# A change to a kernel

A Trainium2 kernel in raw Bass. Each change is traced through the code before it is run; then its result is given, and at the end why.

## The inputs

From the reference program:

~~~python
D_MODEL = 1024
BATCH = 1
SEQ = 512
DEPTH = 1
HEAD_DIM = 64
HEADS_PER_GROUP = D_MODEL // 2 // HEAD_DIM
ATTN_PATTERN = ((128, 1), (512, 4), (2048, 16))
N_ATTN_GROUPS = len(ATTN_PATTERN)
ATTN_WIDTH = HEADS_PER_GROUP * HEAD_DIM
QKV_GROUP_WIDTH = N_ATTN_GROUPS * ATTN_WIDTH
BLK = 128
SSM_WIDTH = D_MODEL // 2
SSM_GROUP = 16
SSM_GROUPS = SSM_WIDTH // SSM_GROUP
SSM_STATE = 64
DT_MIN = 1e-3
DT_MAX = 1e-1
D_FF = ((8 * D_MODEL + 3 * 256 - 1) // (3 * 256)) * 256
EPS = 1e-6
IN_COLS = 3 * QKV_GROUP_WIDTH + SSM_WIDTH + 2 * D_MODEL
SPLIT_POINTS = (QKV_GROUP_WIDTH, 2 * QKV_GROUP_WIDTH, 3 * QKV_GROUP_WIDTH,
                3 * QKV_GROUP_WIDTH + SSM_WIDTH, 3 * QKV_GROUP_WIDTH + SSM_WIDTH + D_MODEL)
kernel_name = "hybrid_gated_dilated_attn_s5_swiglu"
_drawn_inputs = setup_inputs
def setup_inputs(seed: int = 0) -> dict:
    key = jax.random.key(seed)
    ks = jax.random.split(key, 24)
    f32 = jnp.float32
    def normal(k, shape, scale):
        return jax.random.normal(k, shape, f32) * scale
    n_idx = jnp.arange(SSM_STATE, dtype=f32)
    return {
        "x": normal(ks[0], (BATCH, SEQ, D_MODEL), 1.0),
        "g_mix": 1.0 + normal(ks[1], (DEPTH, D_MODEL), 0.02),
        "w_in": normal(ks[2], (DEPTH, D_MODEL, IN_COLS), D_MODEL ** -0.5),
        "g_q": 1.0 + normal(ks[3], (DEPTH, HEAD_DIM), 0.02),
        "g_k": 1.0 + normal(ks[4], (DEPTH, HEAD_DIM), 0.02),
        "w_attn_proj": normal(ks[5], (DEPTH, ATTN_WIDTH, D_MODEL), ATTN_WIDTH ** -0.5),
        "lambda_re": -0.5 + normal(ks[6], (DEPTH, SSM_GROUPS, SSM_STATE), 0.01),
        "lambda_im": math.pi * n_idx + normal(ks[7], (DEPTH, SSM_GROUPS, SSM_STATE), 0.01),
        "log_dt": jax.random.uniform(ks[8], (DEPTH, SSM_GROUPS), f32, math.log(DT_MIN), math.log(DT_MAX)),
        "b_re": normal(ks[9], (DEPTH, SSM_GROUPS, SSM_STATE, SSM_GROUP), (2 * SSM_GROUP) ** -0.5),
        "b_im": normal(ks[10], (DEPTH, SSM_GROUPS, SSM_STATE, SSM_GROUP), (2 * SSM_GROUP) ** -0.5),
        "c_re": normal(ks[11], (DEPTH, SSM_GROUPS, SSM_GROUP, SSM_STATE), (2 * SSM_STATE) ** -0.5),
        "c_im": normal(ks[12], (DEPTH, SSM_GROUPS, SSM_GROUP, SSM_STATE), (2 * SSM_STATE) ** -0.5),
        "d_skip": normal(ks[13], (DEPTH, SSM_WIDTH), 1.0),
        "w_glu_a": normal(ks[14], (DEPTH, SSM_WIDTH, D_MODEL), SSM_WIDTH ** -0.5),
        "w_glu_b": normal(ks[15], (DEPTH, SSM_WIDTH, D_MODEL), SSM_WIDTH ** -0.5),
        "w_out": normal(ks[16], (DEPTH, D_MODEL, D_MODEL), D_MODEL ** -0.5),
        "g_ffn": 1.0 + normal(ks[17], (DEPTH, D_MODEL), 0.02),
        "w_ffn_gate": normal(ks[18], (DEPTH, D_MODEL, D_FF), D_MODEL ** -0.5),
        "w_ffn_up": normal(ks[19], (DEPTH, D_MODEL, D_FF), D_MODEL ** -0.5),
        "w_ffn_down": normal(ks[20], (DEPTH, D_FF, D_MODEL), D_FF ** -0.5),
    }
def setup_inputs(seed=0):
    import zlib
    import numpy as np
    out = dict(_drawn_inputs(seed))
    spreads = {}
    factors = {'g_mix': 8.0,
     'g_q': 8.0,
     'g_k': 8.0,
     'lambda_re': 64.0,
     'lambda_im': 39.088,
     'log_dt': 39.408,
     'b_re': 55.128,
     'b_im': 56.256,
     'c_re': 55.448,
     'c_im': 55.392,
     'g_ffn': 3.942}
    for name, (base, spread) in spreads.items():
        noise = np.random.default_rng([zlib.crc32(name.encode()), seed]).standard_normal(out[name].shape)
        drawn = base * np.exp(spread * noise) if base else spread * noise
        out[name] = __import__('jax').numpy.asarray(drawn.astype(out[name].dtype))
    for name, factor in factors.items():
        out[name] = (out[name] * factor).astype(out[name].dtype)
    return out
~~~

## The kernel

This version passes the check below. Parts that the changes do not touch are left out, as marked.

~~~python
from contextlib import ExitStack
import numpy as np
import concourse.bass as bass
from concourse import mybir
F32 = mybir.dt.float32
F32R = mybir.dt.float32r
ALU = mybir.AluOpType
ACT = mybir.ActivationFunctionType
AX_X = mybir.AxisListType.X
P = 128
SEQ = 512
DM = 1024
TB = SEQ // P
KT = DM // P
HD = 64
NPAIR = 4
# ... lines 17 to 52 left out
def build(nc, t):
    with ExitStack() as ctx:
# ... lines 55 to 132 left out
        o_sum = sb(attn_stack, "o_sum", [P, NPAIR * 2, SEQ])
# ... lines 134 to 144 left out
        V_AT, V_STEP = 3072, 12544
        vt = [off(V_AT + b * V_STEP, 1536).rearrange("p (g n c) -> p g n c", g=3, n=TB) for b in range(2)]
# ... lines 147 to 166 left out
        sg = off(19456, 1024).rearrange("p (m t) -> p m t", m=2)
        y_out = off(4096, 4096).rearrange("p (k t) -> p k t", k=KT)
        hn = s_raw[:, 2 * FP:2 * FP + 8]
        t_raw = [s_raw[:, 2 * FP + 8 + 2 * n:2 * FP + 10 + 2 * n].rearrange("p m t -> p (m t)").rearrange("p (k t) -> p k t", k=4)
                 for n in range(4)]
        wx = [wx_t[:, n] for n in range(2)]
        s1_f, s2_f = ([off(23552 + 1024 * n + 512 * p, 512) for p in range(2)] for n in range(2))
        s3_f, s4_f = off(25600, 512), off(26112, 512)
        c_out = off(4096, 2048).rearrange("p (b g t) -> p b g t", b=4, g=2)
        p1_f, u2_f, u3_f, u4_f = (off(6144 + 512 * n, 512) for n in range(4))
        ps = ctx.enter_context(nc.psum_tensor("ps", [P, 8, 512], F32))
        z_d = nc.dram_tensor("z_d", (9, SEQ, AW), F32, kind="Internal").ap()
        u_d = nc.dram_tensor("u_d", (NG * CH, CL, NC), F32, kind="Internal").ap()
        k_d = nc.dram_tensor("k_d", (NG, CH, CL * CH), F32, kind="Internal").ap()
        y_d = nc.dram_tensor("y_d", (NG * CH, CL, NC), F32, kind="Internal").ap()
        o_d = nc.dram_tensor("o_d", (SEQ, 4 * NPAIR), F32, kind="Internal").ap()
        w_d = nc.dram_tensor("w_d", (2, 2 * NPAIR, SEQ), F32, kind="Internal").ap()
        raw_landed = [sem(f"raw_landed{s}") for s in range(WRAW)]
        w_hi_done, w_lo_done = sem("w_hi_done"), sem("w_lo_done")
        gemm_steps = sem("gemm_steps")
        act_evac, dve_evac = sem("act_evac"), sem("dve_evac")
        misc_act, misc_dve = sem("misc_act"), sem("misc_dve")
        params_in = sem("params_in")
        xt_loaded = [sem(f"xt_loaded{n}") for n in range(TB + 1)]
        raw_first, w_hi_first, w_lo_first = sem("raw_first"), sem("w_hi_first"), sem("w_lo_first")
        gains_in, ident_in = sem("gains_in"), sem("ident_in")
        sq_done, sq_sum, norm_sums, norm_eps, norm_done = (
            sem("sq_done"), sem("sq_sum"), sem("norm_sums"), sem("norm_eps"), sem("norm_done"))
        norm_spread = sem("norm_spread")
        z_root, z_newton = sem("z_root"), sem("z_newton")
        zt_k_in, yT_in = sem("zt_k_in"), sem("yT_in")
        act_tab, dve_tab, pool_tab = sem("act_tab"), sem("dve_tab"), sem("pool_tab")
        table_prods = sem("table_prods")
        hT_hi_done, hT_lo_done = sem("hT_hi_done"), sem("hT_lo_done")
        h2_hi_done, h2_lo_done, x1_squared, x1_added, x1_sums, norm2_eps, norm2_done, norm2_spread = (
            sem("h2_hi_done"), sem("h2_lo_done"), sem("x1_squared"), sem("x1_added"), sem("x1_sums"), sem("norm2_eps"),
            sem("norm2_done"), sem("norm2_spread"))
        ffn_evac, silu_done = sem("ffn_evac"), sem("silu_done")
        u_stored, uc_loaded = sem("u_stored"), sem("uc_loaded")
        last_z_stored = sem("last_z_stored")
        z_stored, z_sq, z_sum, z_scaled, z_step = sem("z_stored"), sem("z_sq"), sem("z_sum"), sem("z_scaled"), sem("z_step")
        w1_filled, kall_done, kall_out = sem("w1_filled"), sem("kall_done"), sem("kall_out")
        k_stored, toep_in, xst_zeroed = sem("k_stored"), sem("toep_in"), sem("xst_zeroed")
        s_done, scan_step, xst_done, y_done = sem("s_done"), sem("scan_step"), sem("xst_done"), sem("y_done")
        y_stored, yT_hi_done, yT_lo_done = sem("y_stored"), sem("yT_hi_done"), sem("yT_lo_done")
        zt_qk_in, zt_v_in = sem("zt_qk_in"), sem("zt_v_in")
        qk_turned, scores_done, prob_done, prob_turned, o_done = (
            sem("qk_turned"), sem("scores_done"), sem("prob_done"), sem("prob_turned"), sem("o_done"))
        stats_done, stats_out, stats_in = sem("stats_done"), sem("stats_out"), sem("stats_in")
        cmb_dve, cmb_act, shares_done, shares_turned, shares_flat_done, shares_stored, spread_used, a_done, aT_hi_done, aT_lo_done = (
            sem("cmb_dve"), sem("cmb_act"), sem("shares_done"), sem("shares_turned"), sem("shares_flat_done"), sem("shares_stored"),
            sem("spread_used"), sem("a_done"),
            sem("aT_hi_done"), sem("aT_lo_done"))
        shares_spread = [sem(f"shares_spread{i}") for i in range(NPAIR)]
        glu_done, mix_mul, mix_done, mix_hi_done, mix_lo_done = (
            sem("glu_done"), sem("mix_mul"), sem("mix_done"), sem("mix_hi_done"), sem("mix_lo_done"))
        x1_in = sem("x1_in")
        hn_done, t_done, b_hi_done, b_lo_done = sem("hn_done"), sem("t_done"), sem("b_hi_done"), sem("b_lo_done")
        sum_done, op_hi_done, op_lo_done, op_used = sem("sum_done"), sem("op_hi_done"), sem("op_lo_done"), sem("op_used")
        p1_copied, c_steps, c_silu = sem("p1_copied"), sem("c_steps"), sem("c_silu")
        s_raw_done, s_hi_done, s_lo_done = sem("mid_done"), sem("mid_hi_done"), sem("mid_lo_done")
        down_done, out_done, out_stored = sem("down_done"), sem("out_done"), sem("out_stored")
        MA_C, MA_W1, MA_K, MA_Y = 1, 5, 6, 10
        MD_W1, MD_S = 4, 5
        MA_PAIR, MD_PAIR = 11, 15
        MA_ATT, MD_ATT = MA_Y + NPAIR * MA_PAIR, MD_S + NPAIR * MD_PAIR
# ... lines 233 to 241 stand in the diff
        AE_GLU, DE_GLU = AE_G + 8, DE_G + 8
        DE_MIX = DE_GLU + 8
        DE_OUT = DE_MIX + 8
        BANK = (4, 5, 6, 0, 1, 2, 3)
        C_U2, C_U3, C_21, C_U4, C_22, C_11, C_12 = range(1, 8)
        BANK_READ = (0, C_U2, C_U3, C_21, C_22, C_11, C_12)
        TILE_OF = {0: 0, 3: 2, 5: 2}
        SUM_OF = {4: 1, 1: 2, 2: 3, 6: 4}
        def unit(f, p):
            return 2 * (f - FP) + p
        def op_at(i, r):
            if i >= 3:
                return (w_hi, w_lo)[r][:, (i - 3) // 2, (i - 3) % 2 * 512:(i - 3) % 2 * 512 + 512]
            return wx[r][:, i * 512:(i + 1) * 512]
        def partner(i, r):
            if i < 3:
                at = (hT_hi, hT_lo)[r][:, 2 + 2 * i:4 + 2 * i]
            else:
                at = (h2_hi, h2_lo)[r][:, 2 * (i - 3):2 * (i - 3) + 2]
            return at.rearrange("p m t -> p (m t)").rearrange("p (k t) -> p k t", k=4)
        def partner_raw(i):
            if i in (0, 5, 6):
                k, t0 = {0: (0, 0), 5: (4, 0), 6: (4, 256)}[i]
                return hn[:, k:k + 4, t0:t0 + 256]
            return t_raw[{1: 1, 2: 2, 3: 3, 4: 0}[i]]
        def op_raw(i, p):
            if i in TILE_OF:
                half = 512 if i == 3 else 0
                return w_raw[:, p + TILE_OF[i], half:half + 512]
            return {1: s2_f[p], 2: s3_f, 4: s1_f[p], 6: s4_f}[i]
        def tile_landed(f, j):
            return 64 * (f - FP) + 8 * W_DOWN + (64 if j else 48)
        def wait_apart(eng, *waits):
            values = [eng.to_reg(value) for _, value in waits]
            eng.wait_ge(params_in, PARAMS)
            for (s, _), value in zip(waits, values):
                eng.wait_ge(s, value)
        def store_z(eng, sec, par):
            eng.dma_start(z_d[bass.ds(sec, 1)].rearrange("s (m p) c -> p (s m) c", p=P),
                          zs[:, bass.ds(par, 1)].rearrange("p b m c -> p (b m) c")).then_inc(z_stored, 16)
        TAB = {}
        ctx.enter_context(nc.allow_non_contiguous_dma(reason="small parameters"))
        block = ctx.enter_context(nc.Block())
        def in_cols(cc):
            return lambda j, h: t["w_in"][bass.ds((2 * j + h) * P, P), bass.ds(cc * 512, 512)]
        def cols(w, c):
            return lambda j, h: w[(2 * j + h) * P:(2 * j + h + 1) * P, c * 512:(c + 1) * 512]
        @block.sync
        def _(sp):
            def load(w, j, src, slot=None):
                if not (isinstance(w, int) and w < WRAW):
                    sp.wait_ge(w_lo_done, w - WRAW + 1)
                for h in range(2):
                    sp.dma_start(w_raw[:, j % WRAW, h * 512:(h + 1) * 512], src(j, h)).then_inc(raw_landed[j % WRAW], 16)
            for n, (k, k_end) in enumerate(X_PIECES):
                if n == 1:
                    sp.dma_start(small[:, 0:SMALL - 1], t["small"]).then_inc(gains_in, 16)
                if n == 3:
                    sp.wait_ge(raw_landed[0], 16)
                if n == 4:
                    load(W_V0 + 2, 2, in_cols(6))
                sp.dma_start(xt[:, k:k_end], t["xt"][:, k:k_end]).then_inc(xt_loaded[n], 16)
            load(W_V0 + 3, 3, in_cols(6))
            pin = lambda dst, src: sp.dma_start(dst, src).then_inc(params_in, 16)
            pin(states[:, LR:DT + 1, :].rearrange("p n q -> p (n q)"), t["poles"])
# ... lines 307 to 335 left out
            def load_rows(sec, dst, i, done):
                src = z_d[sec][:, bass.ds(i * P, P)]
# ... lines 338 to 347 left out
            def load_values(i):
                for g in range(3):
                    load_rows(6 + g, late[:, bass.ds((i % 2) * V_STEP + (V_AT + g * 512), 512)], i, zt_v_in)
# ... lines 351 to 357 left out
            with sp.Fori(1, NPAIR) as i:
# ... lines 359 to 362 left out
                sp.wait_ge(o_done, 4 * i - 3)
# ... lines 364 to 381 left out
            with sp.Fori(0, FP) as f:
                for j in range(4):
                    sp.wait_ge(w_lo_done, W_FFN - WRAW + 1 + j + 4 * f)
                    for h, name in enumerate(("w_ffn_gate", "w_ffn_up")):
                        sp.dma_start(w_raw[:, j, h * 512:(h + 1) * 512].rearrange("p (k c) -> p k c", k=2),
                                     t[name][2 * j * P:(2 * j + 2) * P, bass.ds(f * 256, 256)]
                                     .rearrange("(k p) c -> p k c", p=P)).then_inc(raw_landed[j], 16)
            def blocks(f, j):
                for g, name in enumerate(("w_ffn_gate", "w_ffn_up")):
                    for h in range(2):
                        sp.dma_start(w_raw[:, j].rearrange("p (m h g c) -> p m h g c", m=2, h=2, g=2)[:, :, h, g],
                                     t[name][(2 * j + h) * P:(2 * j + h + 1) * P, bass.ds(f * 256, 256)]
# ... lines 394 to 404 left out
            def down(j, row):
                for h in range(2):
                    sp.dma_start(w_raw[:, j, h * 512:(h + 1) * 512],
                                 t["w_ffn_down"][bass.ds(row * P, P), h * 512:(h + 1) * 512]).then_inc(raw_landed[j], 16)
# ... lines 409 to 580 left out
        def _(act):
# ... lines 582 to 630 left out
            def z_squares(c):
# ... lines 632 to 635 left out
                zc = zs[:, bass.ds(c % 2, 1)].rearrange("p b m c -> p (b m c)")
# ... lines 637 to 643 left out
            def z_chunk(w0, c, first):
# ... lines 645 to 656 left out
                for m in (0, 2):
                    evac_rows(zs[:, bass.ds(c % 2, 1), m].rearrange("p b c -> p (b c)"), m, w0 + 4 * c + 3)
# ... lines 659 to 685 left out
            with act.Fori(0, NPAIR // 2) as i2:
                for b in range(2):
# ... lines 688 to 692 left out
                    for u in range(9):
                        if u < 8:
                            act.wait_ge(misc_dve, MD_S + md_scores(u) + MD_PAIR * i)
# ... lines 696 to 705 left out
                        if u == 5:
                            act.wait_ge(yT_in, 32)
                            nc.scalar.activation(yT_hi[:, bass.ds(i, 1)].rearrange("p m (c i) -> p (m c) i", i=CL),
                                                 yT_raw[:, bass.ds(i, 1)].rearrange("p m (i c) -> p (m c) i", i=CL),
                                                 ACT.Copy).then_inc(yT_hi_done, 1)
                        if u >= 1:
# ... lines 712 to 714 left out
                            if v >= 4:
                                act.wait_ge(o_done, 4 * i + v // 2 - 1)
# ... lines 717 to 719 left out
                    for m in range(4):
                        g = gate[:, bass.ds(i * 4 + m, 1)].rearrange("p b c -> p (b c)")
# ... lines 722 to 739 left out
            for i in range(NPAIR):
                for h in range(2):
                    act.dma_start(shares[h * HD:(h + 1) * HD, i],
                                  w_d[:, 2 * i + h].unsqueeze(0).to_broadcast([HD, 2, SEQ])).then_inc(shares_spread[i], 16)
# ... lines 744 to 789 left out
            def op_hi(f, p, i, first=False):
# ... lines 791 to 793 left out
                elif i >= 3:
# ... lines 795 to 817 left out
            def mid_hi(row, j, q):
                act.wait_ge(gemm_steps, 4 * (W_DOWN + j - 1) + 4 * q)
                nc.scalar.activation(hT_hi[:, j % 2], s_raw[:, bass.ds(row, 1)].rearrange("p b c -> p (b c)"),
# ... lines 821 to 867 left out
        def _(dve):
# ... lines 869 to 909 left out
            tab(V.tensor_scalar(gqk[:, 2:3], gqk[:, 2:3], HD ** -0.5, None, ALU.mult))
# ... lines 911 to 962 left out
            def z_sums(c):
                dve.wait_ge(z_sq, c + 1)
                V.tensor_reduce(z_ss, zsq[:, 0:2048].rearrange("p (g e) -> p g e", e=HD), AX_X, ALU.add).then_inc(z_step, 1)
                dve.wait_ge(z_step, 2 * c + 1)
                V.tensor_scalar(z_ss, z_ss, 1.0 / HD, EPS, ALU.mult, ALU.add).then_inc(z_step, 1)
                dve.wait_ge(z_step, 2 * c + 2)
                V.reciprocal(z_r, z_ss).then_inc(z_sum, 1)
            def z_scale(c):
                zh = zs[:, bass.ds(c % 2, 1)].rearrange("p b m (g e) -> p (b m g) e", e=HD)
# ... lines 972 to 980 left out
                V.tensor_tensor(zh, zh, z_r.unsqueeze(2).to_broadcast([P, 32, HD]), ALU.mult).then_inc(z_scaled, 1)
            def z_chunk(c, first=False, also=(), tables=(0, 0, 0, 0)):
# ... lines 983 to 998 left out
                for step in also[1:2]:
                    step()
                dve.wait_ge(z_stored, 16 * c + 16)
                for m in (1, 3):
                    evac_rows(zs[:, bass.ds(c % 2, 1), m].rearrange("p b c -> p (b c)"), m, W_QK + 4 * c + 3)
            z_chunk(0, True, tables=(2, 1, 2, 1))
            z_chunk(1, tables=(2, 0, 0, 1))
            dve.wait_ge(uc_loaded, 16 * CL)
            for f in (1, 3, 5, 7):
                dve.wait_ge(w1_filled, f + 1)
                V.tensor_copy(w1T[:, f // 4, f % 4 * 4:f % 4 * 4 + 4].rearrange("p q x -> p (q x)"),
                              ps[:, 4 + f % 4]).then_inc(misc_dve, 1)
            dve.wait_ge(dve_tab, n_tab[0] + 1)
            dve.wait_ge(misc_act, MA_K)
            kd = kall[:, :, 0:CH]
            V.tensor_tensor(kd, kd, dadd, ALU.add).then_inc(kall_out, 1)
            with dve.Fori(2, 4) as c:
                z_chunk(c)
            n_scan = [0]
            def scan(ins, sync=True):
                n_scan[0] += 1
                ins.then_inc(scan_step, 1)
                if sync:
                    dve.wait_ge(scan_step, n_scan[0])
            s_re = ps[:, 4:6, :].rearrange("p b x -> p (b x)")
            s_im = ps[:, 6:8, :].rearrange("p b x -> p (b x)")
            r_re, r_im = rot_f[:, 0:1024], rot_f[:, 1024:2048]
            tmp = kall_f
            zr, zi, yr, yi = turned
            grid = lambda a: a.rearrange("p (q c) -> p q c", q=NPR)
            cut_c = lambda a: grid(a)[:, :, 0:NC - 1]
            def to_states(r, half_step, op):
                for h in range(2):
                    rows = slice(64 * h, 64 * h + 64)
                    ins = V.tensor_tensor(xst[rows, r, :, h, 1:NC], cut_c(turned[r])[rows], cut_c(tmp)[rows], op)
                    if r == 0 or h == 0:
                        half_step(ins)
                    else:
                        ins.then_inc(xst_done, 1)
            def turn_re():
                dve.wait_ge(s_done, 1)
                dve.wait_ge(pool_tab, TAB["all"])
                dve.wait_ge(k_stored, 64)
                scan(V.tensor_tensor(zr, s_re, r_re, ALU.mult), False)
                scan(V.tensor_tensor(tmp, s_im, r_im, ALU.mult))
                scan(V.tensor_tensor(zr, zr, tmp, ALU.add))
            def turn_im():
                scan(V.tensor_tensor(zi, s_im, r_re, ALU.mult), False)
                V.tensor_tensor(tmp, s_re, r_im, ALU.mult).then_inc(misc_dve, 1)
                dve.wait_ge(misc_dve, MD_S)
                dve.wait_ge(scan_step, n_scan[0])
                scan(V.tensor_tensor(zi, zi, tmp, ALU.subtract))
            def scan_re():
                scan(V.tensor_tensor_scan(yr, m8row_f, zr, 0.0, ALU.mult, ALU.add))
            def scan_im():
                scan(V.tensor_tensor_scan(yi, m8row_f, zi, 0.0, ALU.mult, ALU.add))
            def back_re():
                dve.wait_ge(xst_zeroed, 1)
                scan(V.tensor_tensor(cut_c(zr), cut_c(yr), cut_c(r_re), ALU.mult), False)
                scan(V.tensor_tensor(cut_c(tmp), cut_c(yi), cut_c(r_im), ALU.mult))
                to_states(0, scan, ALU.subtract)
            def back_im():
                scan(V.tensor_tensor(cut_c(zi), cut_c(yi), cut_c(r_re), ALU.mult), False)
                scan(V.tensor_tensor(cut_c(tmp), cut_c(yr), cut_c(r_im), ALU.mult))
                to_states(1, scan, ALU.add)
            z_chunk(4, also=(turn_re, turn_im))
# ... lines 1065 to 1073 stand in the diff
                                norm_all[:, :], ALU.mult).then_inc(dve_evac, 1)
            with dve.Fori(0, NPAIR // 2) as i2:
                for b in range(2):
                    i = i2 * 2 + b
                    lo(W_GATE + 1 + 4 * i, 1)
                    for g in range(3):
                        dve.wait_ge(qk_turned, 6 * i + g + 4)
                        V.tensor_copy(kT[:, g], ps[:, 4 + (3 + g) % 4]).then_inc(misc_dve, 1)
                    for u in range(10):
                        if u < 8:
                            n, h = u // 2, u % 2
                            wait_apart(dve, (scores_done, 8 * i + u + 1),
                                       *([(prob_done, 8 * i + u - 1)] if u >= 2 else []))
                            k0 = 0 if n else P
                            V.tensor_tensor_reduce(negs[:, u % 2, k0:256], ps[:, 4 + u % 2, k0:256], masks[:, k0:256],
                                                   -1.0, 3.0e38, ALU.add, ALU.min, ost[b][:, 0, n, h, 0:1])
                            V.tensor_tensor_reduce(negs[:, u % 2, 256:512], ps[:, 4 + u % 2, 256:512], masks[:, 256:512],
                                                   -1.0, 3.0e38, ALU.add, ALU.min, ost[b][:, 1, n, h, 0:1]
                                                   ).then_inc(misc_dve, 1)
                        if u == 6:
                            wait_apart(dve, (yT_hi_done, i + 1))
                            V.tensor_tensor(yT_lo[:, bass.ds(i, 1)].rearrange("p m (c i) -> p (m c) i", i=CL),
# ... lines 1096 to 1105 stand in the diff
                        if u in (1, 4, 7):
                            lo(W_GATE + u // 3 + 2 + 4 * i, u // 3 + 2)
                        if u == 8:
                            for m in range(3):
                                gate_out(i, m)
                    gate_out(i, 3)
            n_cmb = [0]
            def step(ins, sync=True):
                n_cmb[0] += 1
                ins.then_inc(cmb_dve, 1)
                if sync:
                    dve.wait_ge(cmb_dve, n_cmb[0])
            stat = lambda s, e: (stats_nat, stats[:, 0])[1 - s].rearrange("p n (g e) -> p n g e", e=2)[:, :, :, e]
            def combine():
                dve.wait_ge(stats_in, 16)
                step(V.tensor_tensor(cmb[:, 2, 0], stat(0, 0), stat(1, 0), ALU.min))
                for s in range(2):
                    step(V.tensor_tensor(cmb[:, 0, s], cmb[:, 2, 0], stat(s, 0), ALU.subtract), s == 1)
                dve.wait_ge(cmb_act, 1)
                for s in range(2):
                    step(V.tensor_tensor(cmb[:, 3, s], cmb[:, 1, s], stat(s, 1), ALU.mult), s == 1)
                step(V.tensor_tensor(cmb[:, 2, 0], cmb[:, 3, 0], cmb[:, 3, 1], ALU.add))
                step(V.reciprocal(cmb[:, 2, 1], cmb[:, 2, 0]))
                for s in range(2):
                    ins = V.tensor_tensor(shares_nat.rearrange("p (s g n) -> p s n g", s=2, n=TB)[:, s], cmb[:, 1, s], cmb[:, 2, 1], ALU.mult)
                ins.then_inc(shares_done, 1)
            def combined(i):
                dve.wait_ge(shares_spread[i], 32)
                V.tensor_tensor(a_raw[:, i], o_sum[:, 2 * i], shares[:, i, 0], ALU.mult)
                V.tensor_tensor(a_tmp[:, i], o_sum[:, 2 * i + 1], shares[:, i, 1], ALU.mult).then_inc(spread_used, 1)
                dve.wait_ge(spread_used, i + 1)
                V.tensor_tensor(a_raw[:, i], a_raw[:, i], a_tmp[:, i], ALU.add).then_inc(a_done, 1)
            def gated(c, w):
                for m in range(4):
                    dve.wait_ge(gemm_steps, 4 * (w + 3) + m + 1)
                    dve.wait_ge(act_evac, AE_G + 4 * c + m + 1)
                    V.tensor_tensor(sgb[:, m], sgb[:, m], ps[:, m], ALU.mult).then_inc(dve_evac, 1)
            w = W_MIX
            for j in range(1, 4):
                lo(w + j, w + j)
            combine()
            lo(w + 4, w + 4)
            gated(0, w)
            w += 4
            lo(w + 1, w + 1)
            lo(w + 2, w + 2)
            for i in range(2):
                combined(i)
            lo(w + 3, w + 3)
            for i in range(2, NPAIR):
                combined(i)
            lo(w + 4, w + 4)
            for k in range(4):
                dve.wait_ge(aT_hi_done, k + 1)
                V.tensor_tensor(aT_lo[:, k], a_raw[:, k], aT_hi[:, k].bitcast(F32), ALU.subtract
                                ).then_inc(aT_lo_done, 1)
            gated(1, w)
            w += 4
            for c in range(2):
                lo(w + 1, w + 1)
                lo(w + 2, w + 2)
                for m in range(4):
                    dve.wait_ge(gemm_steps, 4 * (w + 1) + m + 1)
                    ga = gate[:, 4 * c + m]
                    V.tensor_tensor(ga, ga, ps[:, m], ALU.mult).then_inc(dve_evac, 1)
                    dve.wait_ge(dve_evac, DE_GLU + 4 * c + m + 1)
# ... lines 1172 to 1201 left out
            def columns_out(f):
                for m in range(4):
                    dve.wait_ge(gemm_steps, 4 * (W_FFN + 3) + m + 1 + 16 * f)
                    out = sg[:, m] if m < 2 else s_raw[:, bass.ds(f * 2 + m - 2, 1)].rearrange("p b c -> p (b c)")
                    V.tensor_tensor(out, ps[:, m], norm_all[:, :], ALU.mult).then_inc(ffn_evac, 1)
            def gated(f):
                for m in range(2):
                    dve.wait_ge(silu_done, 2 * f + m + 1)
                    dve.wait_ge(ffn_evac, 4 * f + m + 3)
                    s_at = s_raw[:, bass.ds(f * 2 + m, 1)].rearrange("p b c -> p (b c)")
# ... lines 1212 to 1243 left out
            def merge_of(f, i):
# ... lines 1245 to 1247 left out
                elif i == 2:
                    merged(f, C_U3, u3_f, 2, u2_f, needs=C_U2)
                elif i == 3:
                    dve.wait_ge(s_raw_done, 2 * f)
                    merged(f, C_21, blk(2), 3, u3_f, ALU.subtract, needs=C_U3)
                elif i == 4:
                    merged(f, C_U4, u4_f, 4, u2_f)
                    merged(f, C_22, blk(3), 4, u3_f)
                elif i == 5:
                    merged(f, C_11, blk(0), 5, p1_f)
                elif i == 6:
                    merged(f, C_12, blk(1), 6, u4_f, needs=C_U4)
            def gated_up(f):
                dve.wait_ge(c_silu, f - (FP - 1))
                V.tensor_tensor(s_raw[:, bass.ds(2 * f, 2)].rearrange("p m (t x) -> p (m t) x", t=2), c_out[:, :, 0], c_out[:, :, 1],
# ... lines 1263 to 1272 left out
            def mid_lo(row, j):
                dve.wait_ge(s_hi_done, row + 1)
                V.tensor_tensor(hT_lo[:, j % 2], s_raw[:, bass.ds(row, 1)].rearrange("p b c -> p (b c)"),
# ... lines 1276 to 1335 left out
        def _(pe):
            T = nc.tensor
            def products(w, j, first, last, operands, bank_free, ready=None, bank0=0):
                for m in range(4):
# ... lines 1340 to 1345 left out
                    for h in range(2):
                        for k, (a, b) in enumerate(((0, 0), (1, 0), (0, 1))):
                            lhsT, rhs = operands(m, h, (w_hi, w_lo)[b][:, j % WSPL, h * 512:(h + 1) * 512], a)
                            ins = T.matmul(ps[:, bank0 + m], lhsT, rhs, start=first and h == 0 and k == 0,
# ... lines 1350 to 1374 left out
            for _ in range(WARM):
                T.matmul(ps[:, 7, 0:P], ones[:, :], ones[:, :], start=True, stop=True)
            for h in range(2):
                for k, (a, b) in enumerate(((0, 0), (1, 0), (0, 1))):
# ... lines 1379 to 1381 left out
                    elif k == 1:
# ... lines 1383 to 1385 left out
                    for m in range(4):
                        ins = T.matmul(ps[:, m], h_acts[a][:, h, m * P:(m + 1) * P], (w_hi, w_lo)[b][:, 0, h * 512:(h + 1) * 512],
# ... lines 1388 to 1397 left out
            for n in range(TB):
                ins = T.matmul(ps[:, 6, 2 * n:2 * n + 2], sq[:, n * P:(n + 1) * P], ones[:, 0:2], start=True, stop=True)
# ... lines 1400 to 1409 left out
            for n in range(TB):
                ins = T.matmul(ps[:, 7, n * P:(n + 1) * P], norm_row[:, n:n + 1].to_broadcast([P, P]), ident[:, :],
# ... lines 1412 to 1425 left out
            for f in range(8):
                if f >= 4:
                    pe.wait_ge(misc_act if f % 2 == 0 else misc_dve, (MA_C if f % 2 == 0 else 0) + (f - 4) // 2 + 1)
                for x in range(4):
                    ins = T.transpose(ps[:, 4 + f % 4, x * P:(x + 1) * P],
# ... lines 1431 to 1433 left out
            for q in range(NPR):
                for r in range(2):
                    ins = T.matmul(ps[32 * (q % 4):32 * (q % 4) + 32, 4, q // 4 * P:(q // 4 + 1) * P],
# ... lines 1437 to 1440 left out
                run(columns(W_QK + 4 * c, 4, by_token, h_acts, alternating(AE_U + 2 + 2 * c, DE_U + 2 + 2 * c)))
            pe.wait_ge(uc_loaded, 16 * CL)
            pe.wait_ge(misc_act, MA_K)
            pe.wait_ge(misc_dve, MD_W1)
            for r in range(2):
                for q in range(NPR):
                    for h in range(2):
                        ins = T.matmul(ps[64 * h:64 * h + 64, 4 + 2 * r + q // 8, q % 8 * NC:(q % 8 + 1) * NC],
                                       w1T[:, r, q, 64 * h:64 * h + 64], uc[:, 2 * q + h], start=True, stop=True)
            ins.then_inc(s_done, 1)
            with pe.Fori(4, 7) as c:
                run(columns(W_QK + 4 * c, 4, by_token, h_acts, alternating(AE_U + 2 + 2 * c, DE_U + 2 + 2 * c)))
            pe.wait_ge(xst_done, 1)
            pe.wait_ge(toep_in, 16 * CL)
            def y_at(q, h):
                return (4 + h, q * NC) if q < 8 else (4 + q // 4, (q % 4 * 2 + h) * NC)
            def from_kernel(q):
                for h in range(2):
                    bank, at = y_at(q, h)
                    for c in range(2):
                        ins = T.matmul(ps[64 * c:64 * c + 64, bank, at:at + NC], toep[:, 2 * q + h, 64 * c:64 * c + 64],
                                       uc[:, 2 * q + h], start=False, stop=True, skip_group_check=True)
                return ins
            def out_rows(r, q):
                return ca[:, r, q, 1:CL + 1].rearrange("p k c -> p (k c)")
            for b in (2, 3):
                for q in range(4 * b - 8, 4 * b - 4):
                    for r in range(2):
                        for c in range(2):
                            for h in range(2):
                                T.matmul(ps[64 * c:64 * c + 64, 4 + h, q * NC:(q + 1) * NC],
                                         out_rows(r, q)[64 * h:64 * h + 64, 64 * c:64 * c + 64],
                                         xst[64 * h:64 * h + 64, r, q, h], start=r == 0 and q == 0,
                                         stop=r == 1, skip_group_check=True)
                for q in range(4 * b, 4 * b + 4):
                    at = q % 4 * 2 * NC
                    for r in range(2):
                        T.matmul(ps[:, 4 + b, at:at + 2 * NC], out_rows(r, q), xst[:, r, q].rearrange("p h c -> p (h c)"),
                                 start=r == 0 and q % 4 == 0, stop=r == 1, skip_group_check=True)
            for q in range(NPR):
                ins = from_kernel(q)
                if q in (7, 11, 15):
                    ins.then_inc(y_done, 1)
            def scores(i, n):
                heads = (slice(0, 64), slice(64, 128))
                k0 = 0 if n else P
                q = slice(n * P, (n + 1) * P)
                for h in range(2):
                    if n:
                        pe.wait_ge(misc_dve, MD_S + md_scores(2 * n - 2 + h) + MD_PAIR * i)
                    T.matmul(ps[:, 4 + h, k0:256], qT[heads[h], 0, q], kT[heads[h], 0, n * P - P + k0:n * P + P],
                             start=True, stop=True)
                for g in (1, 2):
                    for h in range(2):
                        ins = T.matmul(ps[:, 4 + h, (g + 1) * P:(g + 2) * P], qT[heads[h], g, q], kT[heads[h], g, q],
                                       start=True, stop=True)
                        if g == 2:
                            ins.then_inc(scores_done, 1)
            def turn_prob(i, u):
                pe.wait_ge(prob_done, 8 * i + u + 1)
                if u:
                    pe.wait_ge(misc_act, MA_Y + ma_probT(u - 1) + MA_PAIR * i)
                for x in range(0 if u // 2 else 1, 4):
                    ins = T.transpose(ps[:, 6, x * P:(x + 1) * P], prob[:, u % 2, x * P:(x + 1) * P], ident[:, :])
                ins.then_inc(prob_turned, 1)
            def values(i, n, b):
# ... lines 1507 to 1519 stand in the diff
            pe.wait_ge(act_evac, AE_Z)
            pe.wait_ge(dve_evac, DE_Z)
            with pe.Fori(0, NPAIR // 2) as i2:
                for b in range(2):
                    i = i2 * 2 + b
                    pe.wait_ge(zt_qk_in, 16 * 10 * i + 16 * 10)
                    pe.wait_ge(misc_dve, MD_S + md_scores(7) - MD_PAIR + MD_PAIR * i)
                    def gate_bank_free(m):
                        pe.wait_ge(dve_evac, DE_Z - 3 + m + 4 * i)
                    gates = columns(W_GATE + 4 * i, 4, by_feature, h_acts, gate_bank_free)
                    for s in range(6):
                        if s < 3:
                            pe.wait_ge(misc_act, MA_Y + (-3, -2, 0)[s] + MA_PAIR * i)
                        if s == 3:
                            pe.wait_ge(misc_dve, MD_S + MD_PAIR * i)
                        if s == 4:
                            for _ in range(4):
                                next(gates)
                            pe.wait_ge(zt_k_in, 16 * 8 * i + 16 * 8)
                        if s >= 4:
                            pe.wait_ge(misc_act, MA_Y + s - 3 + MA_PAIR * i)
                        for n in range(TB):
                            ins = T.transpose(ps[:, 4 + s % 4, n * P:(n + 1) * P], zt[:, s, n], ident[:, :])
                        ins.then_inc(qk_turned, 1)
                    next(gates)
                    pe.wait_ge(misc_act, MA_Y + 3 + MA_PAIR * i)
                    pe.wait_ge(misc_dve, MD_S + 3 + MD_PAIR * i)
                    for u in range(10):
                        if u < 8 and u % 2 == 0:
                            scores(i, u // 2)
                        for _ in range((1, 1, 1, 2, 1, 1, 2, 1, 0, 1)[u]):
# ... lines 1551 to 1558 stand in the diff
                return lambda m: pe.wait_ge(dve_evac, d0 + m + 1)
            pe.wait_ge(yT_lo_done, 4)
            w = W_MIX
            run(columns(w, 2, by_feature, y_acts, by_dve(DE_G - 4)))
            products_b = columns(w + 2, 2, by_feature, y_acts, by_act(AE_G))
            for _ in range(5):
                next(products_b)
            pe.wait_ge(shares_done, 1)
            pe.wait_ge(misc_act, MA_ATT)
            pe.wait_ge(misc_dve, MD_ATT)
            T.transpose(ps[0:64, 4, 0:P], shares_nat, ident[:, :]).then_inc(shares_turned, 1)
            run(products_b)
            run(columns(w + 4, 2, by_feature, y_acts, by_dve(DE_G)))
            run(columns(w + 6, 2, by_feature, y_acts, by_act(AE_G + 4)))
            for c in range(2):
                run(columns(w + 8 + 2 * c, 2, by_feature, a_acts, by_dve(DE_G + 4 + 4 * c), split_rows(aT_lo_done, 0)))
            for c in range(2):
                run(columns(W_OUT + 4 * c, 4, by_feature, h_acts, by_dve(DE_GLU + 4) if c == 0 else lambda m: None,
                            split_rows(mix_lo_done, 0), 4 * c))
            def ffn(f, j):
                w = W_FFN + j + 4 * f
                pe.wait_ge(w_lo_done, w + 1)
                for m in range(4):
                    if j == 0:
                        if isinstance(f, int):
                            pe.wait_ge(dve_evac, DE_MIX + m + 1)
                        else:
                            pe.wait_ge(ffn_evac, 4 * f - 3 + m)
                    if isinstance(f, int) and m == 0:
                        pe.wait_ge(h2_lo_done, 2 * j + 2)
                    for h in range(2):
                        for k, (a, b) in enumerate(((0, 0), (1, 0), (0, 1))):
                            at_w = m // 2 * 512 + h * 256 + m % 2 * P
                            ins = T.matmul(ps[:, m], (w_hi, w_lo)[b][:, j % WSPL, at_w:at_w + P],
                                           (h2_hi, h2_lo)[a][:, 2 * j + h, :], start=j == 0 and h == 0 and k == 0,
                                           stop=j == 3 and h == 1 and k == 2)
                    ins.then_inc(gemm_steps, 1)
            ffn(0, 0)
            ffn(0, 1)
            pe.wait_ge(x1_added, KT - 1)
            pe.wait_ge(dve_evac, DE_OUT)
            for n in range(TB):
                ins = T.matmul(ps[:, 4, 2 * n:2 * n + 2], x1_sq[:, 0, n * P:(n + 1) * P], ones[:, 0:2], start=True, stop=True)
            ins.then_inc(x1_sums, 1)
            ffn(0, 2)
            pe.wait_ge(norm2_done, 1)
            for n in range(TB):
                ins = T.matmul(ps[:, 5, n * P:(n + 1) * P], norm_row[:, n:n + 1].to_broadcast([P, P]), ident[:, :],
                               start=True, stop=True)
            ins.then_inc(norm2_spread, 1)
            ffn(0, 3)
            with pe.Fori(1, FP) as f:
                for j in range(4):
                    ffn(f, j)
            def seven(f, first=False):
                for p in range(2):
                    for i in range(7):
                        pe.wait_ge(op_lo_done, 7 * unit(f, p) + i + 1)
                        if first and p == 0:
                            pe.wait_ge(b_lo_done, i + 1)
                            if i == 3:
                                pe.wait_ge(ffn_evac, 4 * FP)
                        elif p == 0 and i == 0:
                            pe.wait_ge(p1_copied, f - FP)
                        elif p == 0:
                            pe.wait_ge(c_steps, 7 * (f - FP) - 7 + BANK_READ[i])
                        for g in range(2):
                            for h in range(2):
                                for k, (a, b) in enumerate(((0, 0), (1, 0), (0, 1))):
                                    ins = T.matmul(ps[:, BANK[i], g * 256:g * 256 + 256],
# ... lines 1629 to 1636 left out
            def down(w, j, row, first, last):
                pe.wait_ge(w_lo_done, w + 1)
                pe.wait_ge(s_lo_done, row + 1)
                for x, m in enumerate((7, 4, 5, 6, 0, 1, 2, 3) if first else range(KT)):
                    if first and m == BANK[0]:
                        pe.wait_ge(p1_copied, FB - FP)
                    elif first and m != 7:
                        pe.wait_ge(c_steps, 7 * (FB - 1 - FP) + BANK_READ[BANK.index(m)])
                    for k, (a, b) in enumerate(((0, 0), (1, 0), (0, 1))):
                        ins = T.matmul(ps[:, m], (w_hi, w_lo)[b][:, j % WSPL, m * P:(m + 1) * P], h_acts[a][:, j % 2, :],
# ... lines 1647 to 1649 left out
                    elif x % 2:
# ... lines 1651 to 1663 left out
def parameters(p):
# ... lines 1665 to 1667 left out
    by_tile = lambda a: a[0].reshape(KT, P).T
    log_dt = np.repeat(p["log_dt"][0].reshape(NPR, 2).T, 64, axis=0)
    eye16 = np.tile(np.eye(CH, dtype=np.float32), (P // CH, 1))
    gains = [np.tile(p[name].reshape(HD, 1), (2, 1)) for name in ("g_q", "g_k")]
    x_rows = p["x"][0].T.reshape(KT, P, SEQ).transpose(1, 0, 2)
    return {"xt": x_rows, "poles": np.concatenate([by_state(p["lambda_re"]), by_state(p["lambda_im"]), log_dt], axis=1),
            "bc": np.concatenate([c_tile(p["c_re"]), c_tile(p["c_im"]), b_tile(p["b_re"]), b_tile(p["b_im"])], axis=1),
            "small": np.concatenate([by_tile(p["g_mix"]), by_tile(p["g_ffn"]), eye16, p["d_skip"][0].reshape(4, P).T, *gains],
                                    axis=1)}
def kernel(**inputs):
# ... lines 1678 to 1692 left out
    return np.ascontiguousarray(r.results[0]["out_0"].T)[None]
~~~

## The check

Each version is built for the chip and then run in the instruction-level simulator with its race detector on. The run must end, and the outputs must be finite and agree with the reference within bounds. A version can fail by a data race, a semaphore race, a deadlock, NaN or inf, wrong values, a read of memory that it has not written, or a refusal by the build. The simulator fills memory that was never written with NaN and refuses most reads of bytes that still belong to an earlier tile. The race detector takes semaphore waits and drains, with what follows from them, as order. Queue order serves between TensorE's matmuls and transposes, except in the row-tile case below; on another engine it does not order a compute instruction's write after an earlier compute instruction's read, whatever the distance. It also counts as data races, when nothing orders them, two engines on one PSUM bank and 32-partition quadrant, reads included; two matmuls from different row tiles of one tiling mode into one bank and quadrant; and two Pool instructions in which different Q7 cores both read or both write the same 16 partitions, the cores being counted from each operand's start partition. A wait on an engine's compute instruction covers its earlier compute instructions. Most reads of SBUF or PSUM bytes last written under another tensor's name are refused, padding included.

## Change 1, to the kernel above

~~~diff
--- before.py
+++ after.py
@@ -233,9 +233,9 @@
         def ma_probT(u):
             return 3 + u + 1
         def md_scores(u):
-            return 3 + u + 1 + max(0, (u - 2) // 2)
+            return 3 + u + 1
         def md_out(n):
-            return 3 + min(8, 2 * n + 4) + n + 1
+            return 3 + 8 + n + 1
         AE_U, DE_U = 0, 4
         AE_Z, DE_Z = AE_U + 18, DE_U + 18
         AE_G, DE_G = AE_Z + 16, DE_Z + 16
@@ -1065,9 +1065,9 @@
             z_chunk(5, also=(scan_re, scan_im))
             z_chunk(6, also=(back_re, lambda: None, back_im))
             def add_o(i, n):
-                V.tensor_copy(o_sum[:, bass.ds(2 * i, 1), n * P:(n + 1) * P].rearrange("p b t -> p (b t)"), ps[:, 7, 0:P])
+                V.tensor_copy(o_sum[:, bass.ds(2 * i, 1), n * P:(n + 1) * P].rearrange("p b t -> p (b t)"), ps[:, 7, n % 2 * 256:n % 2 * 256 + P])
                 V.tensor_copy(o_sum[:, bass.ds(2 * i + 1, 1)].rearrange("p o (x y b) -> p (o b) y x", y=4, b=4)[:, n],
-                              ps[:, 7, P:2 * P].rearrange("p (y x) -> p y x", y=4)).then_inc(misc_dve, 1)
+                              ps[:, 7, n % 2 * 256 + P:n % 2 * 256 + 2 * P].rearrange("p (y x) -> p y x", y=4)).then_inc(misc_dve, 1)
             def gate_out(i, m):
                 dve.wait_ge(gemm_steps, 4 * (W_GATE + 3) + m + 1 + 16 * i)
                 V.tensor_tensor(gate[:, bass.ds(i * 4 + m, 1)].rearrange("p b c -> p (b c)"), ps[:, m],
@@ -1096,10 +1096,10 @@
                                             yT_raw[:, bass.ds(i, 1)].rearrange("p m (i c) -> p (m c) i", i=CL),
                                             yT_hi[:, bass.ds(i, 1)].bitcast(F32).rearrange("p m (c i) -> p (m c) i", i=CL),
                                             ALU.subtract).then_inc(yT_lo_done, 1)
-                        if u >= 3 and u % 2:
-                            n = (u - 3) // 2
-                            dve.wait_ge(o_done, 4 * i + n + 1)
-                            add_o(i, n)
+                        if u in (7, 9):
+                            for n in (u - 7, u - 6):
+                                dve.wait_ge(o_done, 4 * i + n + 1)
+                                add_o(i, n)
                         if u == 9:
                             V.tensor_copy(stats.rearrange("p s n c -> p (s n) c")[:, :, bass.ds(4 * i, 4)],
                                           ost[b].rearrange("p s n h e -> p (s n) (h e)")).then_inc(stats_done, 1)
@@ -1507,13 +1507,13 @@
                 pe.wait_ge(misc_act, MA_Y + ma_probT(2 * n + 1) + MA_PAIR * i)
                 if n == 0:
                     pe.wait_ge(zt_v_in, 16 * 9 * i + 16 * 9)
-                else:
-                    pe.wait_ge(misc_dve, MD_S + md_out(n - 1) + MD_PAIR * i)
+                elif n >= 2:
+                    pe.wait_ge(misc_dve, MD_S + md_out(1) + MD_PAIR * i)
                 terms = ([(0, 0, n - 1)] if n else []) + [(0, 1, n), (1, 2, n), (1, 3, n)]
                 for s, blk, key in terms:
                     g = (0, 0, 1, 2)[blk]
                     for h in range(2):
-                        ins = T.matmul(ps[h * HD:(h + 1) * HD, 7, s * P:(s + 1) * P], vt[b][:, g, key, h * HD:(h + 1) * HD],
+                        ins = T.matmul(ps[h * HD:(h + 1) * HD, 7, n % 2 * 256 + s * P:n % 2 * 256 + (s + 1) * P], vt[b][:, g, key, h * HD:(h + 1) * HD],
                                        probT[:, (2 * n + h) % 4, blk * P:(blk + 1) * P],
                                        start=blk in ((0 if n else 1), 2), stop=blk in (1, 3))
                 ins.then_inc(o_done, 1)
@@ -1551,8 +1551,9 @@
                             next(gates)
                         if 1 <= u < 9:
                             turn_prob(i, u - 1)
-                        if u >= 3 and u % 2:
-                            values(i, (u - 3) // 2, b)
+                        if u in (5, 9):
+                            for n in (u // 2 - 2, u // 2 - 1):
+                                values(i, n, b)
             def by_act(a0):
                 return lambda m: pe.wait_ge(act_evac, a0 + m + 1)
             def by_dve(d0):
~~~

### Trace

1. The diff, hunk by hunk.
- Hunk 1: `md_scores(u)` becomes `3 + u + 1`, `md_out(n)` becomes `3 + 8 + n + 1`; both are counts of `misc_dve`.
- Hunk 2: `add_o` reads PSUM bank 7 at column offset `n % 2 * 256` and writes `o_sum`.
- Hunk 3: VectorE calls `add_o` in pairs at u = 7 (n = 0, 1) and u = 9 (n = 2, 3), each behind `o_done`.
- Hunk 4: `values` has no `misc_dve` wait for n = 1, waits `md_out(1)` for n = 2, 3, and writes bank 7 at offset `n % 2 * 256`.
- Hunk 5: TensorE calls `values` at u = 5 (n = 0, 1) and u = 9 (n = 2, 3). It touches `vt[b]`, `probT`, `misc_act`, `o_done`.

2. The `misc_dve` count per pair, above the base `MD_S + MD_PAIR * i`. The three `kT` copies give 1 to 3. In the u loop the scores block comes first and `add_o` later in the same trip. Scores u = 0..7 give 4..11, which equals the new `md_scores(u)`. At u = 7, `add_o` 0 and 1 give 12 and 13; at u = 9, `add_o` 2 and 3 give 14 and 15. `md_out(1)` = 13 matches, and the total 15 equals `MD_PAIR`. The count is consistent.

3. Are the waits in `values` satisfiable? Each call starts with `pe.wait_ge(misc_act, MA_Y + ma_probT(2 * n + 1) + MA_PAIR * i)`. At u = 5 the code runs `turn_prob(i, u - 1)`, so units 0..4 have been issued, and `values` 0 and 1 need the `probT` copies of units 1 and 3. At u = 9 units 0..7 have been issued, and `values` 2 and 3 need copies 5 and 7. No call asks for a unit whose transpose comes later on the TensorE queue.

4. The `probT` ring. `values(i, n)` reads slots `(2 * n + h) % 4`: n = 0 and 2 read slots 0, 1; n = 1 and 3 read slots 2, 3. The ScalarE guard printed is `act.wait_ge(o_done, 4 * i + v // 2 - 1)` for `v >= 4`; the line defining `v` and the copy itself are left out. With `v` as the unit index, which `ma_probT` suggests, units 4 and 5 wait for `values` 0 and units 6 and 7 for `values` 1, the last readers of those slots.

5. Does that guard form a cycle with the later `values`? Copy 4 needs `o_done` ≥ 4i + 1, given at TensorE u = 5. TensorE first needs copy 4 in `turn_prob(i, 5)`, through `ma_probT(u - 1)`, at u = 6, after both `values` calls. At u = 5, `turn_prob(i, 4)` needs copy 3, which has `v < 4` and no such guard, and `prob_done` 8i + 5, from scores unit 4, issued by TensorE at u = 4. The chain runs forward.

6. Does VectorE stall TensorE? `scores(i, 3)` at u = 6 waits `md_scores(4)` = 8 and `md_scores(5)` = 9, both issued before any `add_o`. At u = 7 VectorE waits `o_done` 4i + 1 and 4i + 2, both given at TensorE u = 5. TensorE at u = 9 waits 13, which needs VectorE past scores unit 7 (`scores_done` 8i + 8 from TensorE u = 6) and past `yT_hi_done` i + 1, given by ScalarE at its u = 5. None of these depends on TensorE u = 9. No deadlock follows from the printed lines.

7. Bank 7, writes against reads within a pair. `values` 0 writes columns 0:256 and `values` 1 writes 256:512, all four quadrants through `h * HD`. The wait removed for n = 1 was `md_out(0)`, which kept `values` 1 behind the read of result 0. The columns are now disjoint, but the Trainium skill, page "PSUM — Partial Sum Buffer", states that two engines on one bank and quadrant collide even at different addresses. So the question is whether `add_o(i, 0)` is ordered after `values(i, 1)`.

8. The first half. `add_o(i, 0)` waits directly only `dve.wait_ge(o_done, 4 * i + n + 1)`, that is 4i + 1. Before it, at u = 7, VectorE has passed `(scores_done, 8 * i + u + 1)` = 8i + 8. That increment sits on a matmul of `scores(i, 3)`, issued at TensorE u = 6, after `values` 0 and 1 at u = 5. A wait on an engine's compute instruction covers its earlier compute instructions, so both writes precede both reads. The later `values` 2 and 3 sit behind `md_out(1)` = 13, which covers all four copies. This half is ordered.

9. The second half, i = 0. TensorE at u = 9 issues `values` 2 (columns 0:256, `o_done` to 3) and then `values` 3 (columns 256:512, `o_done` to 4). VectorE at u = 9 runs `for n in (u - 7, u - 6)`: it waits `o_done` ≥ 3 and at once reads `ps[:, 7, 0:P]` and `ps[:, 7, P:2 * P]`. The wait for 4 comes only after those two copies.

10. Does an earlier VectorE wait cover `values` 3? At u = 8, `gate_out(i, 0..2)` waits `gemm_steps` for gate matmuls; VectorE passes these before it reaches u = 9. In the TensorE trip the `next(gates)` calls stand before the `values` calls, so every gate matmul of that loop precedes `values` 2 and 3 and covers neither. The last scores wait covers only u = 6. `lo(w + ...)` calls occur at u in (1, 4, 7), and at that point `values` 3 cannot have been issued for u = 1, 4, since it needs count 13.

11. The `lo` at u = 7 follows the increment to 13, and its body is left out. It cannot wait on `values` 3 through a printed semaphore other than `o_done`, and the TensorE work issued after `values` 3 belongs to later code.

12. The other direction: does `values` 3 wait for `add_o(i, 2)`? Its waits are `ma_probT(7)` on `misc_act` and `md_out(1)` = 13 on `misc_dve`. `add_o(i, 2)` gives 14, which `values` 3 does not wait for. Copy 7 on ScalarE waits `o_done` 4i + 2, not VectorE. So the reads of columns 0:256 by `add_o(i, 2)` and the matmul writes of columns 256:512 by `values(i, 3)` are two engines on bank 7, same quadrants, with no order. The check counts this as a data race.

13. Written bits. Each `start=True` clears the bits of bank 7 on the two quadrants of its `h`, and leaves data. For n ≥ 1, blk 0 starts, blk 1 adds, blk 2 starts in new columns, blk 3 adds; each group ends before the next start on those quadrants. Result n in the other half keeps its data. The sums are right.

14. Across pairs. `values(i + 1, 0)` follows `pe.wait_ge(misc_dve, MD_S + MD_PAIR * i)` at s = 3, which is count 15 of the previous pair, so the last reads of bank 7 are covered. The wait at `md_scores(7) - MD_PAIR` = 11 covers the last scores read of banks 4 and 5. The `vt` reload wait `sp.wait_ge(o_done, 4 * i - 3)` stands among lines left out, so its target is not judged.

15. Weighing. Counts agree, the printed waits form no cycle, and the accumulation is sound. One fault stands: `add_o(i, 2)` reads bank 7 while `values(i, 3)` writes the same bank and quadrants, first at i = 0, u = 9, and the missing order holds on every schedule. The version is expected to fail with a data race on PSUM bank 7.

Verdict before the run: it fails with a data race (chance of passing: 5 in 100).

### Result

The version failed with a data race.

~~~text
PsumBankConflict: PSUM bank conflict (core 0): DVE READ(ps) and the earlier PE WRITE(ps) both use PSUM bank 7, partitions 0-31, and nothing orders them: the earlier instruction is PE instruction #1456 and engine DVE is only synchronized with PE instructions through #1449.
Prior Instruction I-5490 :  PE Matmult out=[dt.float32@ps_set+3968:[[4096, 64], [1, 128]]] in=[dt.float32@late_set+11136:[[26624, 128], [1, 128]], dt.float32@late_set+4480:[[26624, 128], [1, 64]]] start_tensor_calc=False stop_tensor_calc=True tile_size=(128, 64) tile_position=(0, 0) 
Current Instruction I-3205 : DVE TensorCopy out=[dt.float32@o_sum_set:R[DVE_tmp_3210][[4096, 128], [1, 128]]] in=[dt.float32@ps_set+3584:[[4096, 128], [1, 128]]] 
~~~

## Trying a fix

Steps 9, 10 and 12 found this fault. PE #1456 writes `ps_set+3968`, columns 384:512 of bank 7, in `values(0, 3)`. I-3205 reads column 0 onward in `add_o(0, 2)`; #1449 is the last matmul that `o_done` 3 covers. Both `o_done` waits of a pair must precede its first read.

~~~diff
--- before.py
+++ after.py
@@ -1098,6 +1098,6 @@
                                             ALU.subtract).then_inc(yT_lo_done, 1)
                         if u in (7, 9):
+                            dve.wait_ge(o_done, 4 * i + u - 5)
                             for n in (u - 7, u - 6):
-                                dve.wait_ge(o_done, 4 * i + n + 1)
                                 add_o(i, n)
                         if u == 9:
~~~

The wait is now 4i + 2 at u = 7 and 4i + 4 at u = 9, so all writes of a pair precede its four reads. `values` 3 needs only `misc_dve` count 13 and the `probT` copy 7, neither behind `add_o` 2, so no cycle arises. The `misc_dve` counts and space stay the same. The remaining risk is a fault in later pairs or left-out lines that the first stop hid. Chance of passing: 90 in 100.

The patched version passed the check.

The run confirms that the raised wait orders `values(i, 3)` before the copies of `add_o(i, 2)`; the patched version was not run on a chip. It cures the fault and gives up that overlap. At u = 7 the earlier scores wait already gave the order. The forecast that copy 7 is not behind `add_o` 2 rested on left-out ScalarE lines; the run ended without a deadlock. No other printed place needs mending.

## Why change 1 failed

The rule that decides the case comes from the message and from the Trainium skill, page "PSUM — Partial Sum Buffer": two engines on one bank and quadrant collide even at disjoint columns. In the starting kernel the wait on `md_out(n - 1)` held each `values` with n ≥ 1 behind the previous copy. By that page, an overlap on a chip raises `PSUM_COLLISION` and can give the reader wrong data (not run).

The trace in hindsight. Steps 9, 10 and 12 decided it and hold.

Steps 4, 5 and 12 rested on left-out ScalarE lines, step 11 on the left-out body of `lo`, and step 14 left the `vt` reload wait open. The message settles step 11: nothing ordered VectorE behind the `values(i, 3)` matmul that it names. The patched version keeps the other hunks and passes, so in the simulator the `probT` ring, the counts, the `vt` reload and the accumulation flags hold together; no run tested one of those hunks alone.

To carry over. When two matmul results are packed into column halves of one PSUM bank and a wait is dropped, check that each VectorE read of one half is ordered against every TensorE write to the other half on the same quadrants. Disjoint columns give no protection. Either the read waits for the last write that may run beside it, or that write waits for the read; the starting kernel used the second for a following result, and the patch uses the first within each pair.
